# A change to a kernel

A Trainium2 kernel in raw Bass. Each change is traced through the code before it is run; then its result is given, and at the end why.

## The inputs

From the reference program:

~~~python
D_MODEL = 1024
BATCH = 1
SEQ = 1024
DEPTH = 1
DEC_BATCH = 8
DEC_SEQ = 1
PAST_LEN = 8192
PAGE_SIZE = 128
EPS = 1e-6
POOL_GROUPS = 4
POOL_IN = D_MODEL // 2
POOL_GC = POOL_IN // POOL_GROUPS
POOL_OUT_GC = D_MODEL // POOL_GROUPS
POOL_WINDOWS = (2, 4, 8, 16)
POOL_HIST = max(POOL_WINDOWS) - 1
RET_HEADS = 4
RET_DK = D_MODEL // 8
RET_DV = D_MODEL // RET_HEADS
RET_CHUNK = 128
ROPE_BASE = 10000.0
N_GROUPS = 4
EXPERTS_PER_GROUP = 8
N_EXPERTS = N_GROUPS * EXPERTS_PER_GROUP
TOP_K_EXPERT = 2
D_EXPERT = D_MODEL // 4
MOE_BLOCK = 128
QK_W = RET_HEADS * RET_DK
V_W = RET_HEADS * RET_DV
IN_SPLITS = (POOL_IN, POOL_IN + QK_W, POOL_IN + 2 * QK_W, POOL_IN + 2 * QK_W + V_W, POOL_IN + 2 * QK_W + V_W + D_MODEL)
IN_WIDTH = POOL_IN + 2 * QK_W + V_W + 2 * D_MODEL
kernel_name = 'hybrid_pool_retention_hmoe_step'
_drawn_inputs = setup_inputs
def setup_inputs(seed: int = 0) -> dict:
    key = jax.random.key(seed)
    ks = jax.random.split(key, 18)
    def nrm(k, shape, scale):
        return jax.random.normal(k, shape, jnp.float32) * scale
    return {
        'x_prompt': nrm(ks[0], (BATCH, SEQ, D_MODEL), 1.0),
        'x_sample': nrm(ks[1], (DEC_BATCH, DEC_SEQ, D_MODEL), 1.0),
        'state_pool': nrm(ks[2], (DEPTH, DEC_BATCH, POOL_HIST, POOL_IN), 1.0),
        'state_ret': nrm(ks[3], (DEPTH, DEC_BATCH, RET_HEADS, RET_DK, RET_DV), 0.5),
        'g_mix': 1.0 + nrm(ks[4], (DEPTH, D_MODEL), 0.05),
        'w_in': nrm(ks[5], (DEPTH, D_MODEL, IN_WIDTH), D_MODEL ** -0.5),
        'w_pool': nrm(ks[6], (DEPTH, POOL_GROUPS, POOL_GC, POOL_OUT_GC), POOL_GC ** -0.5),
        'pool_scale': 1.0 + nrm(ks[7], (DEPTH, D_MODEL), 0.1),
        'ret_gn': 1.0 + nrm(ks[8], (DEPTH, D_MODEL), 0.05),
        'w_out': nrm(ks[9], (DEPTH, D_MODEL, D_MODEL), D_MODEL ** -0.5),
        'g_ffn': 1.0 + nrm(ks[10], (DEPTH, D_MODEL), 0.05),
        'w_grp': nrm(ks[11], (DEPTH, D_MODEL, N_GROUPS), D_MODEL ** -0.5),
        'w_exp': nrm(ks[12], (DEPTH, D_MODEL, N_GROUPS, EXPERTS_PER_GROUP), D_MODEL ** -0.5),
        'w1': nrm(ks[13], (DEPTH, N_EXPERTS, D_MODEL, D_EXPERT), D_MODEL ** -0.5),
        'w3': nrm(ks[14], (DEPTH, N_EXPERTS, D_MODEL, D_EXPERT), D_MODEL ** -0.5),
        'w2': nrm(ks[15], (DEPTH, N_EXPERTS, D_EXPERT, D_MODEL), D_EXPERT ** -0.5),
        'g_final': 1.0 + nrm(ks[16], (D_MODEL,), 0.05),
    }
def setup_inputs(seed=0):
    import zlib
    import numpy as np
    out = dict(_drawn_inputs(seed))
    spreads = {}
    factors = {}
    for name, (base, spread) in spreads.items():
        noise = np.random.default_rng([zlib.crc32(name.encode()), seed]).standard_normal(out[name].shape)
        drawn = base * np.exp(spread * noise) if base else spread * noise
        out[name] = __import__('jax').numpy.asarray(drawn.astype(out[name].dtype))
    for name, factor in factors.items():
        out[name] = (out[name] * factor).astype(out[name].dtype)
    return out
~~~

## The kernel

This version passes the check below. Parts that the changes do not touch are left out, as marked.

~~~python
from contextlib import ExitStack
import numpy as np
import concourse.bass as bass
from concourse import mybir
F32 = mybir.dt.float32
F32R = mybir.dt.float32r
BF16 = mybir.dt.bfloat16
I32 = mybir.dt.int32
ALU = mybir.AluOpType
ACT = mybir.ActivationFunctionType
AX = mybir.AxisListType.X
P = 128
D = 1024
KT = D // P
SEQ, NB, NTOK = 1024, 8, 1032
NT = 9
CH = SEQ // P
TC = NTOK // 3
H = 4
DV = 256
EPS = 1e-6
HIST = 15
SPAN = HIST + SEQ + 16 * NB
# ... lines 24 to 105 left out
def newton_rsqrt(steps, eng, x, y, half, t, rounds=3):
    steps.do(eng.tensor_scalar(half, x, -0.5, None, ALU.mult))
    for r in range(rounds):
# ... lines 109 to 111 left out
        last = eng.tensor_tensor(y, y, t, ALU.mult)
# ... lines 113 to 115 left out
NEWTON = 12
# ... lines 117 to 125 left out
def step_kernel(nc, x_prompt, x_sample, state_pool, state_ret, g_mix, w_in, w_pool, pool_scale, ret_gn,
# ... lines 127 to 135 left out
    with ExitStack() as ctx:
        def sem(name):
            return ctx.enter_context(nc.semaphore(name))
        banks = [ctx.enter_context(nc.psum_tensor(f"bank{i}", [P, 512], F32)) for i in range(8)]
# ... lines 140 to 144 left out
        small = whole.place("small", [P, 96], F32)
# ... lines 146 to 167 left out
        state = rb.place("state", [P, DV], F32)
        sst = [rb.place(f"sample_state{i}", [P, 2, DV], F32) for i in range(2)]
# ... lines 170 to 187 left out
        ks = nc.alloc_sbuf_tensor_at("ks", [P, P], F32R, offset=rb.where["kz0"])
# ... lines 189 to 272 left out
        STAT, MEAN, VAR, GUESS, HALF, TMP, NOW, GCOL, EPSC, GFCOL = 48, 54, 55, 56, 57, 58, 60, 72, 80, 84
# ... lines 274 to 278 left out
        def root_of_means(act, a, b):
            return act.activation(small[:, MS + a:MS + b], small[:, SS + a:SS + b], ACT.Sqrt,
                                  bias=small[:, EPSC:EPSC + 1])
# ... lines 282 to 284 left out
        HC0 = 2 * P + 16
        def head_tab(h, a, n):
            return hc[:, bass.ds(h, 1), a:a + n].rearrange("p a b -> p (a b)")
# ... lines 288 to 290 left out
        def head_col(j):
            return small[:, NOW + j:NOW + j + 1]
# ... lines 293 to 298 left out
        ss_in = [sem(f"sample_state_in{i}") for i in range(2)]
        ss_out = [sem(f"sample_state_out{i}") for i in range(2)]
        st_out, u_out, fixed_out = sem("state_out"), sem("u_out"), sem("fixed_out")
# ... lines 302 to 313 left out
        by_pe = {n: sem(n) for n in (
            "xt_mm", "g_col_mm", "uqk_mm", "g_mm", "v_mm", "kt_mm", "sc_mm", "o_mm", "kv_mm", "skv_mm", "so_mm",
# ... lines 316 to 318 left out
        by_act = {n: sem(n) for n in (
            "sq_done", "h_hi", "w_hi", "u_ev", "hist_ev", "ut_ev", "kz_ev", "v_ev", "sig_done",
# ... lines 321 to 323 left out
        by_dve = {n: sem(n) for n in (
            "zeroed", "normed", "g_col", "now_ready", "h_lo", "w_lo", "qk_ev", "wp_ready", "pool_ready", "scm_done", "qx_done",
            "state_new", "rstd_done", "o_used", "on_ready", "pg_ready", "kblk_done", "gates_sum", "s_upd",
# ... lines 327 to 333 left out
        S = {**by_pe, **by_act, **by_dve, **by_pool, **by_sp}
# ... lines 335 to 340 left out
        def after(n):
            return max(n, 0) + 1 if isinstance(n, int) else n + 1
        def carried(eng, who):
            eng.sem_inc(carrier[who], 1)
        block = ctx.enter_context(nc.Block())
        def piece(q, h):
            if q < 6:
                j, k = q // 2, 4 * (q % 2)
                col = (0, 512, 1024)[j] + h * P
                return w_in[:, k:k + 4, bass.ds(col, P)], [w[:, j, k:k + 4, :] for w in wuqk], (4, P)
            j, k = (q - 6) // 4, 2 * ((q - 6) % 4)
            col = (1536, 2560, 3584)[j] + h * DV
            return w_in[:, k:k + 2, bass.ds(col, DV)], [w[:, j, k:k + 2, :] for w in wvg], (2, DV)
        def load_piece(eng, q, h, n):
            eng.wait_ge(S["w_lo"], after(n - 2))
# ... lines 356 to 361 left out
        def row_tile(buf, t):
            return buf[:, t, :] if isinstance(t, int) else buf[:, bass.ds(t, 1), :].rearrange("p a n -> p (a n)")
        WOUT0 = 18 * H
        def load_wout(eng, q):
            eng.wait_ge(S["w_lo"], after(WOUT0 + q - 2))
# ... lines 367 to 371 left out
        def round_wout_rest(act, ks):
            for k in ks:
                act.wait_ge(wo_in[k - 3], 16)
                act.activation(wo[k][0][:, :], wo_raw[k - 3][:, :], ACT.Copy).then_inc(S["w_hi"], 1)
        def low_wout_rest(dve, i):
            for k in (3 + i,) if i < 3 else (6, 7):
                dve.wait_ge(S["w_hi"], after(WOUT0 + 6 + k - 2))
                dve.tensor_tensor(wo[k][1][:, :], wo_raw[k - 3][:, :], wo[k][0][:, :], ALU.subtract)\
                    .then_inc(S["w_lo"], 1)
        def wout_half(q, which):
            return wo[q // 2][which][:, (q % 2) * 512:(q % 2 + 1) * 512]
        def round_wout(act, q):
            act.wait_ge(raw_in[q % 3], slot_count(H, q))
            act.activation(wout_half(q, 0), raw[q % 3][:, :], ACT.Copy).then_inc(S["w_hi"], 1)
        def low_wout(dve, q):
            dve.tensor_tensor(wout_half(q, 1), raw[q % 3][:, :], wout_half(q, 0), ALU.subtract)\
                .then_inc(S["w_lo"], 1)
        def of_expert(w, e):
            return w[0, e] if isinstance(e, int) else w[0, bass.ds(e, 1)].rearrange("a d f -> (a d) f")
# ... lines 391 to 399 left out
        def blocks(eng, step):
            for s in range(ROUND):
                step(s, s, 0)
            with eng.Fori(1, ROUNDS) as g:
# ... lines 404 to 417 left out
        def spilled(eng, step, build=None):
            eng.wait_ge(S["spill_known"], after(1))
            many = eng.value_load(spill[0:1, 2 * SPILL:2 * SPILL + 1], min_val=0, max_val=SPILL)
            with eng.If(many > 0):
# ... lines 422 to 424 left out
                with eng.Fori(0, SPILL) as i:
                    live = eng.value_load(spill[0:1, bass.ds(i, 1)], min_val=0, max_val=1)
# ... lines 427 to 438 left out
        def load_mixed(sp, t):
# ... lines 440 to 442 left out
            sp.wait_ge(mix_out[s], 16 * ((5 - s) * (H - 1) + 1) + 16 * (t // 2))
# ... lines 444 to 455 left out
        def first_loads_c(sp, i):
            if i == 0:
                sp.wait_ge(S["v_mm"], after(9 * H))
                load_mixed(sp, 0)
                load_wout_rest(sp)
            elif i == 1:
                sp.wait_ge(S["qk_ev"], after(6 * H))
                load_x(sp, 0)
                load_mixed(sp, 1)
            elif i == 3:
                load_mixed(sp, 2)
                load_x(sp, 1)
        def stage_c_sp(sp):
            sp.wait_ge(S["sum_done"], after(9 * H))
# ... lines 470 to 478 left out
            def weights(b, s, g):
                if is_first(b, 2):
                    sp.wait_ge(S["wo_used"], after(b + 1))
                elif is_first(b, 3):
                    sp.wait_ge(S["w_mm"], after(NT))
                elif is_first(b, 4):
# ... lines 485 to 487 left out
                else:
                    sp.wait_ge(S["up_used"], after(KT * (b - SLOTS + 1)))
                    if not isinstance(b, int):
                        carried(sp, "sp")
# ... lines 492 to 494 left out
                if not is_first(b, SLOTS + 1):
                    sp.wait_ge(S["down_used"], after(4 * (b - SLOTS)))
                    if not isinstance(b, int):
                        carried(sp, "sp")
# ... lines 499 to 503 left out
            def more(b, i):
                sp.wait_ge(S["down_used"], after(4 * b))
                carried(sp, "sp")
                e = sp.value_load(spill[0:1, bass.ds(i + SPILL, 1)], min_val=0, max_val=NE - 1)
# ... lines 508 to 520 left out
        def stage_c_act(act):
            act.wait_ge(S["v_mm"], after(9 * H))
# ... lines 523 to 535 left out
            def mean(t):
                act.wait_ge(S["x2_done"], after(2 * t + 2))
                act.wait_ge(S["sq2_done"], after(t))
                act.activation(junk_c[:, :], x2[:, t, :], ACT.Square, scale=D ** -0.5,
                               accum_out=small[:, SS + t:SS + t + 1]).then_inc(S["sq2_done"], 1)
# ... lines 541 to 581 left out
            def y_out_of_psum(b, s2):
# ... lines 583 to 587 left out
                for n in range(2):
                    if end:
                        act.wait_ge(S["down_used"], after(4 * b + 2 * n + 2))
                    act.activation(yb[s2][:, n * 512:(n + 1) * 512], banks[5 + n][:, :], ACT.Identity,
                                   scale=slot_w[:, bass.ds(b, 1)]).then_inc(S["y_ev"], 1)
# ... lines 593 to 622 left out
            act.activation(small[:, EPSC + 1:EPSC + 2], small[:, EPSC:EPSC + 1], ACT.Silu)
# ... lines 624 to 641 left out
            act.activation(small[:, EPSC + 1:EPSC + 2], small[:, EPSC:EPSC + 1], ACT.Sqrt)
            for n in range(NT):
# ... lines 644 to 646 left out
                act.activation(junk_f[r, :], x2[r, ORDER[n], :], ACT.Square, scale=D ** -0.5,
                               accum_out=small[r, SS + n:SS + n + 1]).then_inc(S["sq3_done"], 1)
# ... lines 649 to 652 left out
        def three(pe, out, lhs, rhs, first, last):
            pe.matmul(out, lhs[0], rhs[0], start=first, stop=False)
            pe.matmul(out, lhs[0], rhs[1], start=False, stop=False)
            return pe.matmul(out, lhs[1], rhs[0], start=False, stop=last)
        def stage_c_pe(pe, last_samples):
            pe.wait_ge(S["sig_done"], after(9 * H))
# ... lines 659 to 668 left out
            def out_product(t, ks):
                s = t % 2
                if ks[0] == 0:
                    pe.wait_ge(S["m_lo"], after(2 * t + 2))
                    pe.wait_ge(S["x2_done"], after(2 * (t - 1)))
                for k in ks:
                    if t == 0:
                        pe.wait_ge(S["w_lo"], after(WOUT0 + (2 * k + 2 if k < 3 else 4 + k)))
# ... lines 677 to 683 left out
                if ks[-1] == KT - 1:
# ... lines 685 to 716 left out
            def listing(t):
                pe.wait_ge(S["hot_done"], after(t + 1))
                for j in range(2):
                    for a in range(2):
                        mm = pe.matmul(banks[2][:, 0:NE], slot_hot[:, t, j, :], planes[:, t, a, j, :],
# ... lines 722 to 734 stand in the diff
            for t in range(1, NT):
                if t < CH:
                    mixed_over(t + 1)
                out_product(t, range(0, 1))
# ... lines 739 to 775 left out
            def up(b, slot, s2, ks=range(KT)):
                pe.wait_ge(S["a_done"], after(b - 1))
                out = banks[2 + s2][:, :].rearrange("p (j f) -> p j f", j=2)
                for k in ks:
# ... lines 780 to 841 left out
        def stage_c_dve(dve):
            steps = Steps(dve, steps_c)
            do = steps.do
# ... lines 845 to 855 left out
            def norm(t):
                s, rs = t % 2, small[:, RS + t:RS + t + 1]
                dve.wait_ge(S["root2_done"], after(t + 1))
                do(rsqrt_columns(steps, dve, *(small[:, at + t:at + t + 1] for at in (SS, MS, HX, RS, TX))))
# ... lines 860 to 865 left out
            def fold_router():
                dve.wait_ge(S["gf_mm"], after(1))
                do(dve.tensor_copy(small[:, GFCOL:GFCOL + KT], banks[7][:, 0:KT]))
                dve.tensor_tensor(wr[:, :, :], wr[:, :, :], along(small[:, GFCOL:GFCOL + KT], 36), ALU.mult)\
# ... lines 870 to 875 left out
            def picks(t):
# ... lines 877 to 885 left out
                do(dve.tensor_reduce(le, wide[:, :].rearrange("p (g e) -> p e g", g=4), AX, ALU.add))
                do(first_of(le, m1, eq8, rev8, rank, hots[:, 0:8]))
                do(dve.scalar_tensor_tensor(out=le2, in0=hots[:, 0:8], scalar=-3e38, in1=le, op0=ALU.mult, op1=ALU.add))
# ... lines 889 to 895 left out
                dve.tensor_tensor(both_b[:, t, :], chosen[:, 2 * t, :], chosen[:, 2 * t + 1, :], ALU.add)\
# ... lines 897 to 903 left out
                else:
                    dve.wait_ge(S["before_done"], after(t))
                    dve.tensor_tensor(before_b[:, t + 1, :], before_b[:, t, :], both_b[:, t, :], ALU.add)\
                        .then_inc(S["before_done"], 1)
            def places(t):
# ... lines 909 to 913 left out
                do(dve.tensor_reduce(pos[:, 2 * t:2 * t + 2], tmp_pos[:, :, :], AX, ALU.add))
# ... lines 915 to 917 left out
            def add_x(t):
# ... lines 919 to 921 left out
                for n in range(2):
                    half = slice(n * 512, (n + 1) * 512)
                    dve.tensor_tensor(x2[:, t, half], banks[4 - 2 * s + n][:, :], xr[s][:, half], ALU.add)\
                        .then_inc(S["x2_done"], 1)
            dve.wait_ge(S["on_ready"], after(9 * H))
# ... lines 927 to 944 left out
            do(dve.tensor_scalar(idx_pair[:, 0:NE], banks[2][:, 0:NE], 4096.0, None, ALU.add))
            do(dve.tensor_scalar(idx_tok[:, 0:NE], idx_pair[:, 0:NE], 1, None, ALU.logical_shift_right))
            dve.sem_inc(S["routed"], 1)
            rs_all = small[:, RS:RS + NT]
# ... lines 949 to 952 left out
            def pair_weights():
                total, pg, e12 = vec[:, 2, :], vec[:, 7, :], vec[:, 6, :]
                dve.wait_ge(S["exp_done"], after(2))
                dve.tensor_reduce(pg, e4[:, :, :], AX, ALU.add)
                do(dve.tensor_scalar(total, e12, 1.0, None, ALU.add))
# ... lines 958 to 974 left out
            def slot_weights():
                dve.wait_ge(S["list_mm"], after(2))
                dve.tensor_reduce(slot_w[:, 0:NE], banks[7][:, 0:3 * NE].rearrange("p (a e) -> p e a", a=3), AX, ALU.add)\
# ... lines 978 to 1030 left out
            st.do(dve.tensor_reduce(ov_vec[:, 0, 0:1], ov_wide[:, :, :].rearrange("p e k -> p (e k)"), AX, ALU.add))
            dve.tensor_copy(spill[:, 2 * SPILL:2 * SPILL + 1], ov_vec[:, 0, 0:1]).then_inc(S["spill_known"], 1)
            def spill_list():
                ov, ovend, ovstart = (ov_vec[:, i, 0:NE] for i in (1, 2, 3))
                q, rem, blk = (ov_vec[:, i, 0:2 * NT] for i in (4, 5, 6))
                st.do(dve.tensor_reduce(ov, ov_wide[:, :, :], AX, ALU.add))
                st.do(dve.tensor_tensor_scan(ovend, misc[:, ONES:ONES + NE], ov, 0.0, ALU.mult, ALU.add))
# ... lines 1038 to 1040 left out
                st.do(dve.tensor_reduce(q, ov_t8[:, :, :], AX, ALU.add))
                st.do(dve.scalar_tensor_tensor(out=rem, in0=q, scalar=-128.0, in1=pos[:, :], op0=ALU.mult, op1=ALU.add))
# ... lines 1043 to 1046 left out
                st.do(dve.tensor_reduce(blk, ov_tmp[:, :, :], AX, ALU.add))
                st.do(dve.tensor_tensor(blk, blk, q, ALU.add))
# ... lines 1049 to 1062 left out
                st.do(dve.tensor_reduce(ov, ov_w[:, :, :], AX, ALU.add) if NE == SPILL else
                      dve.tensor_reduce(ov[:, 0:SPILL], ov_w[:, :, :], AX, ALU.add))
# ... lines 1065 to 1068 left out
                st.do(dve.tensor_reduce(slot_w[:, NE:NBLK], banks[0][:, 3 * SPILL:6 * SPILL]
                                        .rearrange("p (a e) -> p e a", a=3), AX, ALU.add))
                st.do(dve.tensor_scalar(gap, banks[0][:, 0:SPILL], -4096.0, 4096.0, ALU.mult, ALU.add))
                st.do(dve.tensor_scalar(pair, banks[0][:, 2 * SPILL:3 * SPILL], 2.0 * P, None, ALU.mult))
                st.do(dve.tensor_tensor(pair, pair, banks[0][:, SPILL:2 * SPILL], ALU.add))
                st.do(dve.tensor_tensor(idx_pair[:, NE:NBLK], gap, pair, ALU.add))
# ... lines 1075 to 1086 left out
            def scale_rows(n):
                r, t = rows_of(n), ORDER[n]
                for half in halves_of(n):
                    dve.scalar_tensor_tensor(out=x2[r, t, half], in0=x2[r, t, half], scalar=small[r, RS + n:RS + n + 1],
# ... lines 1091 to 1093 left out
            for kind, n in TAIL:
                if kind == "norm":
                    a, b = NORM_GROUPS[n]
                    dve.wait_ge(S["root3_done"], after(n + 1))
                    many.do(rsqrt_columns(many, dve, *(small[:, at + a:at + b] for at in (SS, MS, HX, RS, TX))))
                else:
                    scale_rows(n)
        def stage_c_pool(pool):
# ... lines 1102 to 1114 left out
            def gather(b, slot, used, index):
                if not is_first(b, SLOTS):
                    pool.wait_ge(xg_in[slot], 16 * (used - 1))
                    carried(pool, "pool")
                    pool.wait_ge(S["xt2_mm"], after(2 * (b - SLOTS + 1)))
                    carried(pool, "pool")
                elif is_first(b, SLOTS) and slot == SLOTS - 1:
                    pool.wait_ge(x2_out, 16 * NT)
                pool.tensor_copy(index[:, :], idx_tok[:, bass.ds(b, 1)]).then_inc(S["icol_done"], 1)
                pool.wait_ge(S["icol_done"], after(b + 1))
                carried(pool, "pool")
                pool.indirect_dma_start(
                    out=xg[slot][:, :], out_offset=None, in_=h2_d,
                    in_offset=bass.IndirectOffsetOnAxis(ap=index[:, :], axis=0),
                    bounds_check=NTOK - 1, oob_is_err=False).then_inc(xg_in[slot], 16)
            def scatter(b, s2, index):
                if is_first(b, 1):
                    pool.wait_ge(x2_out, 16 * NT)
                else:
                    pool.wait_ge(sum_out, 16 * b)
                    carried(pool, "pool")
                pool.wait_ge(S["y_ev"], after(2 * b + 2))
                carried(pool, "pool")
                pool.indirect_dma_start(
                    out=sum_d, out_offset=bass.IndirectOffsetOnAxis(ap=index[:, :], axis=0),
                    in_=yb[s2][:, :], in_offset=None,
                    bounds_check=NTOK - 1, oob_is_err=False, compute_op=ALU.add).then_inc(sum_out, 16)
# ... lines 1142 to 1148 left out
            def more(b, i):
                pool.wait_ge(S["xt2_mm"], after(2 * b))
                carried(pool, "pool")
                pool.wait_ge(sum_out, 16 * b)
                carried(pool, "pool")
# ... lines 1154 to 1156 left out
                carried(pool, "pool")
# ... lines 1158 to 1161 left out
        def _(sp):
# ... lines 1163 to 1191 left out
            def states(d, h, g):
                return d[0, 2 * g:2 * g + 2, bass.ds(h, 1)].rearrange("b a d v -> d (b a) v")
            def store_states(h, g):
                sp.wait_ge(S["s_upd"], after(4 * h + g + 1))
                carried(sp, "sp")
                sp.dma_start(states(ret_s, h, g), sst[g % 2][:, :, :]).then_inc(ss_out[g % 2], 16)
            def load_states(h, g):
                if g >= 2:
                    sp.wait_ge(S["so_mm"], after(4 * h + g - 1))
                    carried(sp, "sp")
                    sp.wait_ge(ss_out[g % 2], 32 * h + 16)
                    carried(sp, "sp")
# ... lines 1204 to 1214 stand in the diff
                store_states(h, 3)
                for s, v in ((ss_out[0], 32), (ss_out[1], 32), (st_out, 16), (u_out, 32)):
                    sp.wait_ge(s, v * h + v)
                    carried(sp, "sp")
                sp.sem_inc(S["head_stored"], 1)
            def head(h, first, last):
                if not first:
# ... lines 1222 to 1224 left out
                    tail(h - 1, pieces)
                    sp.wait_ge(S["o_mm"], after(8 * h))
                    carried(sp, "sp")
                sp.dma_start(hist[0:NB * HIST, :], state_pool[0].rearrange("b r c -> (b r) c")
                             [:, bass.ds(h * P, P)]).then_inc(misc_in, 16)
                if not first:
                    sp.wait_ge(S["wp_ready"], after(h))
                    carried(sp, "sp")
                sp.dma_start(wp_raw[:, :], w_pool[0, bass.ds(h, 1)].rearrange("a c d -> (a c) d"))\
                    .then_inc(misc_in, 16)
                sp.dma_start(ps_b[:, :], pool_scale[0:1, bass.ds(h * DV, DV)].to_broadcast([P, DV]))\
# ... lines 1236 to 1242 left out
                if not first:
                    sp.wait_ge(S["so_mm"], after(4 * h))
                    carried(sp, "sp")
                for g in range(2):
                    load_states(h, g)
                sp.wait_ge(S["ut_ev"], after(h + 1))
                carried(sp, "sp")
# ... lines 1250 to 1259 stand in the diff
            head(H - 1, False, True)
            tail(H - 1, lambda i: first_loads_c(sp, i))
            sp.wait_ge(fixed_out, 16)
            stage_c_sp(sp)
# ... lines 1264 to 1276 left out
        def _(act):
            begin(act, by_act)
            act.wait_ge(S["zeroed"], after(1))
            act.activation(small[:, TX:TX + 1], small[:, SS:SS + 1], ACT.Sqrt).then_inc(S["sq_done"], 1)
            def square(t):
                act.wait_ge(rows_in[t], 32 if t == CH else 16)
                act.wait_ge(S["sq_done"], after(t + 1))
                act.activation(junk_a[:, :], xall[:, t, :], ACT.Square, scale=D ** -0.5,
                               accum_out=small[:, SS + t:SS + t + 1]).then_inc(S["sq_done"], 1)
            def high_group(g, ks):
                at = group_cols(g)
                for k in ks:
                    act.wait_ge(S["xt_mm"], after(KT * g + k + 1))
                    act.activation(hT[0][:, k, at], turned(g, k)[:, 0:at.stop - at.start], ACT.Identity,
                                   scale=small[:, GCOL + k:GCOL + k + 1]).then_inc(S["h_hi"], 1)
# ... lines 1292 to 1311 left out
            def between_u(n):
# ... lines 1313 to 1317 left out
                elif n == 1:
# ... lines 1319 to 1326 left out
            def head(h, first, last):
                act.wait_ge(S["v_mm"], after(9 * h))
                for n in range(3):
                    if first:
# ... lines 1331 to 1347 left out
                for q in range(16 if first else 15, 18):
                    round_piece(act, q, h, None)
                act.wait_ge(S["ht_mm"], after(h + 1))
                tail = line[0][:, HIST + SEQ:SPAN].rearrange("p (b s) -> p b s", s=16)
                act.activation(tail[:, :, 0:HIST], banks[4][:, 0:NB * HIST].rearrange("p (b s) -> p b s", b=NB),
# ... lines 1353 to 1357 left out
                act.wait_ge(S["now_ready"], after(h + 1))
                for c in range(NT):
# ... lines 1360 to 1364 left out
                    if c < CH:
                        act.activation(kz[c % 2][:, :], banks[4][:, 0:P], ACT.Identity, scale=head_col(0))\
                            .then_inc(S["kz_ev"], 1)
                    else:
                        act.activation(ks[:, :], banks[4][:, 0:P], ACT.Copy, scale=P ** -0.5).then_inc(S["kz_ev"], 1)
# ... lines 1370 to 1376 left out
                    act.wait_ge(S["v_mm"], after(9 * h + c + 1))
                    if c < 2:
                        act.wait_ge(S["so_mm"], after(4 * h))
                    else:
                        act.wait_ge(S["kv_mm"], after(8 * h + c - 1))
                    if c < CH:
                        act.activation(vb[c % 2][:, :], banks[2 + c % 2][:, 0:DV], ACT.Copy).then_inc(S["v_ev"], 1)
                        act.wait_ge(S["on_ready"], after(9 * h + c - 1))
                        act.activation(sg[c % 2][:, :], banks[(9 + c) % 2][:, :], ACT.Sigmoid)\
                            .then_inc(S["sig_done"], 1)
                    else:
                        act.activation(vs[64:P, :], banks[2][64:P, 0:DV], ACT.Copy)
                        act.activation(vs[32:64, :], banks[2][64:Q3, 0:DV], ACT.Copy).then_inc(S["v_ev"], 1)
                        act.wait_ge(S["gates_sum"], after(h + 1))
                        act.activation(sg[0][Q3:P, :], sg[0][Q3:P, :], ACT.Sigmoid).then_inc(S["sig_done"], 1)
            head(0, True, False)
            with act.Fori(1, H - 1) as h:
                head(h, False, False)
            head(H - 1, False, True)
            stage_c_act(act)
        @block.tensor
        def _(pe):
# ... lines 1399 to 1401 left out
            def h_over(g):
                for ks in (range(0, 6), range(6, KT)):
                    for t in range(3 * g, 3 * g + 3) if g < 2 else (CH, 6, 7):
                        if ks[0] == 0:
                            pe.wait_ge(S["normed"], after((t if g < 2 else CH) + 1))
                        at = (t % 3) * P if t < CH else 2 * P - (P - NB)
                        for k in ks:
# ... lines 1409 to 1412 left out
            def attend_samples(h, n):
                def grow(g):
                    pe.wait_ge(S["s_upd"], after(4 * h + g - 1))
                    for i in range(2):
                        mm = pe.matmul(banks[2 + g % 2][:, i * DV:(i + 1) * DV], kblk[:, 2 * g + i, :], vs[:, :],
                                       start=True, stop=True)
                    mm.then_inc(S["skv_mm"], 1)
                def read(g):
                    pe.wait_ge(S["s_upd"], after(4 * h + g + 1))
                    for i in range(2):
                        b = 2 * g + i
# ... lines 1424 to 1441 stand in the diff
                        h_over(i // 2)
                    if i == 0:
                        pe.wait_ge(S["g_col"], after(1))
                    elif i >= 2:
# ... lines 1446 to 1448 left out
                    for k in range(KT):
                        if tc == 0 and k % 4 == 0:
                            pe.wait_ge(S["w_lo"], after(2 * j + k // 4 + 1))
# ... lines 1452 to 1460 left out
            def head(h, first):
                if first:
                    first_products()
                for n in range(9 if not first else 0):
# ... lines 1465 to 1468 left out
                    elif n < 5:
# ... lines 1470 to 1472 left out
                    if tc == 0:
                        pe.wait_ge(S["w_lo"], after(18 * h + 2 * (j + 1)))
# ... lines 1475 to 1479 left out
                    if n == 5:
                        pe.wait_ge(misc_in, 48 * h + 48)
                        pe.wait_ge(S["kz_ev"], after(9 * h))
# ... lines 1483 to 1489 left out
                def before(c):
                    pe.wait_ge(S["kz_ev"], after(9 * h + c))
                    at = c * P
                    if c == CH:
                        pe.wait_ge(S["scm_done"], after(8 * h + 8))
                        pe.transpose(banks[4][:, 0:P], kw[:, :], ident).then_inc(S["kt_mm"], 1)
                        return
                    pe.transpose(banks[4][:, 0:P], kT[:, at:at + P], ident).then_inc(S["kt_mm"], 1)
                    if c == 0:
                        pe.wait_ge(S["ut_ev"], after(h + 1))
                        pe.wait_ge(S["qk_ev"], after(6 * h + 6))
# ... lines 1501 to 1513 stand in the diff
                    if c == CH:
                        gates = gates[:, :].rearrange("p (a n) -> p a n", a=2)
                        for k in range(KT):
                            x = hs[:, HSTEP * k:HSTEP * k + P]
                            for wi in range(2):
                                first, last = k == 0 and wi == 0, k == KT - 1 and wi == 1
                                g = pe.matmul(gates, x, wvg[wi][:, 1:3, k, :], start=first, stop=last)
                                m = pe.matmul(v[:, 0:DV], x, wvg[wi][:, 0, k, :], start=first, stop=last)
                        g.then_inc(S["g_mm"], 1)
                        m.then_inc(S["v_mm"], 1)
# ... lines 1524 to 1537 stand in the diff
                    pe.wait_ge(S["pool_ready"], after(h + 1))
                    pe.matmul(banks[6][:, DV:2 * DV], line[1][:, HIST + c * P:HIST + (c + 1) * P], wp[:, :],
                              start=True, stop=True)
                    pe.wait_ge(S["scm_done"], after(8 * h + c + 1))
                    pe.wait_ge(S["v_ev"], after(9 * h + c + 1))
                    o = pe.matmul(banks[6][:, 0:DV], scm[s][:, :], vb[s][:, :], start=True, stop=(c == 0))
                    if c > 0:
                        pe.wait_ge(S["qx_done"], after(7 * h + c))
                        pe.wait_ge(S["state_new"], after(8 * h + c))
                        o = pe.matmul(banks[6][:, 0:DV], qx[s][:, :], state[:, :], start=False, stop=True)
                    o.then_inc(S["o_mm"], 1)
                    pe.wait_ge(S["kz_ev"], after(9 * h + c + 1))
                    pe.wait_ge(S["state_new"], after(8 * h + c))
                    pe.matmul(banks[7][:, 0:DV], kz[s][:, :], vb[s][:, :], start=True, stop=True)\
                        .then_inc(S["kv_mm"], 1)
# ... lines 1553 to 1565 stand in the diff
            _, (hi, lo), (k, w) = piece(q, 0)
            dve.tensor_tensor(lo, raw[q % 3][:, :].rearrange("p (k n) -> p k n", k=k), hi, ALU.subtract)\
                .then_inc(S["w_lo"], 1)
        def low_in_place(dve, q):
            j, k = (q - 6) // 4, 2 * ((q - 6) % 4)
            dve.tensor_tensor(wvg[1][:, j, k:k + 2, :], wvg_raw[:, j, k:k + 2, :], wvg[0][:, j, k:k + 2, :],
                              ALU.subtract).then_inc(S["w_lo"], 1)
        @block.vector
        def _(dve):
            begin(dve, by_dve)
            steps = Steps(dve, steps_dve)
            steps.do(dve.memset(line[0][:, 0:HIST], 0.0))
            steps.do(dve.memset(ps32[:, :], 0.0))
            steps.do(dve.memset(small[:, :], 1.0))
            steps.do(dve.memset(small[:, EPSC:EPSC + 1], EPS))
            front = Steps(dve, steps_front)
            dve.sem_inc(S["zeroed"], 1)
            def normalise(a, b, roots):
                dve.wait_ge(S["root_done"], after(roots))
                front.do(rsqrt_columns(front, dve, *(small[:, at + a:at + b] for at in (SS, MS, HX, RS, TX))))
                for t in range(a, b):
                    dve.tensor_scalar(xall[:, t, :], xall[:, t, :], small[:, RS + t:RS + t + 1], None, ALU.mult)\
                        .then_inc(S["normed"], 1)
            def low_group(g, ks):
                at = group_cols(g)
                for k in ks:
                    dve.wait_ge(S["h_hi"], after(KT * g + k + 1))
                    dve.scalar_tensor_tensor(out=hT[1][:, k, at], in0=turned(g, k)[:, 0:at.stop - at.start],
                                             scalar=small[:, GCOL + k:GCOL + k + 1], in1=hT[0][:, k, at],
# ... lines 1595 to 1599 left out
            dve.tensor_copy(small[:, GCOL:GCOL + KT], banks[0][:, 0:KT]).then_inc(S["g_col"], 1)
# ... lines 1601 to 1613 left out
            before_heads = steps.n
            def between_qk(n):
# ... lines 1616 to 1618 left out
                elif n == 2:
# ... lines 1620 to 1623 left out
                elif n > 2:
                    for q in ((7, 8, 9), (10, 11, 12, 13, 14, 15), (16, 17))[n - 3]:
                        low_first(q)
            per_head, per_tail = 167, 5 + NEWTON
            def finish(h, c):
                r = slice(0 if c < CH else Q3, P)
                s = c % 2
                if c < CH:
                    dve.wait_ge(S["o_mm"], after(8 * h + c + 1))
                else:
                    dve.wait_ge(S["so_mm"], after(4 * h + 4))
                dve.wait_ge(S["sig_done"], after(9 * h + c + 1))
                dve.wait_ge(S["sum_done"], after(9 * h + c))
                o = banks[6][r, 0:DV]
                dve.tensor_tensor(pgate[r, :], banks[6][r, DV:2 * DV], sg[s][r, 0:DV], ALU.mult)\
                    .then_inc(S["pg_ready"], 1)
                steps.do(dve.bn_stats(small[r, STAT:STAT + 6], o))
                carried(dve, "dve")
                steps.do(dve.bn_aggr(small[r, MEAN:MEAN + 2], small[r, STAT:STAT + 6]))
                steps.do(dve.tensor_scalar(small[r, VAR:VAR + 1], small[r, VAR:VAR + 1], EPS, None, ALU.add))
                steps.do(rsqrt_guess(steps, dve, small[r, VAR:VAR + 1], small[r, GUESS:GUESS + 1], bits[r, 9:10]))
            def finish_rest(h, c):
# ... lines 1646 to 1648 left out
                newton_rsqrt(steps, dve, small[r, VAR:VAR + 1], small[r, GUESS:GUESS + 1], small[r, HALF:HALF + 1],
                             small[r, TMP:TMP + 1]).then_inc(S["rstd_done"], 1)
                dve.wait_ge(S["rstd_done"], after(9 * h + c + 1))
                dve.tensor_scalar(onorm[r, :], o, small[r, MEAN:MEAN + 1], small[r, GUESS:GUESS + 1],
                                  ALU.subtract, ALU.mult).then_inc(S["o_used"], 1)
# ... lines 1654 to 1671 stand in the diff
                    steps.n = per_tail
                else:
                    def lows(g):
# ... lines 1675 to 1686 stand in the diff
                        if n > 3:
                            between_qk(n - 3)
                        i, j, tc = [(i, j, tc) for i, (j, tc) in enumerate(FIRST) if j > 0][n - 3]
                    dve.wait_ge(S["uqk_mm"], after(9 * h + i + 1))
                    dve.wait_ge(S["qk_ev"], after(6 * h + n - 3))
                    bank, dst = banks[i % 2], (qT, kT)[j - 1]
                    at = slice(tc * TC, (tc + 1) * TC)
                    dve.tensor_tensor(dst[:, at], bank[:, 0:TC], cs[:, 0, at], ALU.mult)
# ... lines 1695 to 1701 stand in the diff
                def scores(c):
                    dve.wait_ge(S["sc_mm"], after(8 * h + c + 1))
                    if c > 1:
                        dve.wait_ge(S["o_mm"], after(8 * h + c - 1))
                    dve.tensor_tensor(scm[c % 2][:, :], banks[5][:, 0:P], head_tab(h, 0, P), ALU.mult)\
                        .then_inc(S["scm_done"], 1)
                    if c > 0:
                        dve.tensor_tensor(qx[c % 2][:, :], qT[:, c * P:(c + 1) * P], head_tab(h, P, P), ALU.mult)\
                            .then_inc(S["qx_done"], 1)
                def pool_means():
# ... lines 1712 to 1714 left out
                    steps.do(dve.tensor_tensor(a[:, 1:SPAN], u[:, 1:SPAN], u[:, 0:SPAN - 1], ALU.add))
                    for level, (src, dst, lo, gap) in enumerate(((a, b, 3, 2), (b, a, 7, 4), (a, b, 15, 8))):
                        steps.do(dve.scalar_tensor_tensor(
                            out=dst[:, lo:SPAN], in0=src[:, lo - gap:SPAN - gap], scalar=head_col(4 + level),
                            in1=src[:, lo:SPAN], op0=ALU.mult, op1=ALU.add))
                    steps.do(dve.tensor_tensor(b[:, HIST:HIST + 16], b[:, HIST:HIST + 16],
                                               head_tab(h, 2 * P, 16), ALU.mult))
                    steps.do(dve.scalar_tensor_tensor(
                        out=a[:, HIST:SPAN], in0=b[:, HIST:SPAN], scalar=head_col(3), in1=u[:, HIST:SPAN],
                        op0=ALU.mult, op1=ALU.subtract))
                    dve.tensor_copy(ps32[:, 24:32], a[:, HIST + SEQ + HIST:SPAN:16]).then_inc(S["pool_ready"], 1)
                def grow_state(c):
                    dve.wait_ge(S["kv_mm"], after(8 * h + c + 1))
                    if c == 0:
                        dve.wait_ge(S["head_stored"], after(h))
                        ins = dve.tensor_copy(state[:, :], banks[7][:, 0:DV])
                    else:
                        dve.wait_ge(S["state_new"], after(8 * h + c))
                        ins = dve.scalar_tensor_tensor(out=state[:, :], in0=state[:, :], scalar=head_col(1),
                                                       in1=banks[7][:, 0:DV], op0=ALU.mult, op1=ALU.add)
                    ins.then_inc(S["state_new"], 1)
                for c in range(NT):
# ... lines 1737 to 1749 left out
                    if c == CH:
                        dve.wait_ge(S["kz_ev"], after(9 * h + 9))
                        steps.do(dve.scalar_tensor_tensor(out=ks[32:64, :], in0=banks[4][32:64, 0:P], scalar=P ** -0.5,
                                                          in1=ks[32:64, :], op0=ALU.mult, op1=ALU.subtract))
                        dve.tensor_tensor(kblk[:, :, :], ks[:, :].unsqueeze(1).to_broadcast([P, NB, P]),
# ... lines 1755 to 1757 left out
                        dve.wait_ge(S["g_mm"], after(9 * h + 9))
                        steps.do(dve.tensor_copy(sg[0][Q3:P, :], banks[1][64:Q3, :]))
# ... lines 1760 to 1762 left out
                        dve.tensor_tensor(sg[0][Q3:P, :], sg[0][Q3:P, :], banks[1][Q3:P, :], ALU.add)\
                            .then_inc(S["gates_sum"], 1)
                    if c > 0:
                        grow_state(c - 1)
                        finish(h, c - 1)
                        finish_rest(h, c - 1)
                assert steps.n == per_head, steps.n
            head(0, True, False)
            with dve.Fori(1, H - 1) as h:
                head(h, False, False)
            head(H - 1, False, True)
            steps.round_(before_heads - per_tail, H, per_head)
            def lows(g):
# ... lines 1776 to 1782 stand in the diff
        def _(pool):
            begin(pool, by_pool)
            pool.wait_ge(gains_in, 16)
            def head(h):
                for c in range(NT + 1):
                    if c < NT:
                        s = c % 2
                        pool.wait_ge(S["sig_done"], after(9 * h + c + 1))
                        carried(pool, "pool")
                        pool.tensor_tensor(sgn[s], sgn[s], gn_b[:, bass.ds(h * DV, DV)],
                                           ALU.mult).then_inc(S["sgn_done"], 1)
                    if c == 0:
                        continue
                    c1 = c - 1
                    s = c1 % 2
                    pool.wait_ge(S["on_ready"], after(9 * h + c1 + 1))
                    carried(pool, "pool")
                    if c1 >= 2:
                        pool.wait_ge(mix_out[s], 16 * ((5 - s) * h + (c1 - 2) // 2 + 1))
                        carried(pool, "pool")
                    pool.tensor_tensor(mixed[s][:, :], onorm[:, :], pgate[:, :], ALU.add).then_inc(S["sum_done"], 1)
                    pool.wait_ge(S["sum_done"], after(9 * h + c1 + 1))
                    carried(pool, "pool")
                    if c1 < CH:
                        dst, src = mixed_d[c1 * P:(c1 + 1) * P, bass.ds(h * DV, DV)], mixed[s][:, :]
                    else:
                        dst, src = mixed_d[SEQ:NTOK, bass.ds(h * DV, DV)], mixed[s][120:P, :]
                    pool.dma_start(dst, src).then_inc(mix_out[s], 16)
                for s in range(2):
                    pool.wait_ge(mix_out[s], 16 * (5 - s) * (h + 1))
                    carried(pool, "pool")
            with pool.Fori(0, H) as h:
# ... lines 1815 to 1818 left out
_OUTS = [(1, SEQ, D), (NB, 1, D), (1, 1, HIST, 512), (1, 1, H, P, DV), (1, NB, HIST, 512), (1, NB, H, P, DV)]
# ... lines 1820 to 1837 left out
~~~

## The check

Each version is built for the chip and then run in the instruction-level simulator with its race detector on. The run must end, and the outputs must be finite and agree with the reference within bounds. A version can fail by a data race, a semaphore race, a deadlock, NaN or inf, wrong values, a read of memory that it has not written, or a refusal by the build. The simulator fills memory that was never written with NaN and refuses most reads of bytes that still belong to an earlier tile. The race detector takes semaphore waits and drains, with what follows from them, as order. Queue order serves between TensorE's matmuls and transposes, except in the row-tile case below; on another engine it does not order a compute instruction's write after an earlier compute instruction's read, whatever the distance. It also counts as data races, when nothing orders them, two engines on one PSUM bank and 32-partition quadrant, reads included; two matmuls from different row tiles of one tiling mode into one bank and quadrant; and two Pool instructions in which different Q7 cores both read or both write the same 16 partitions, the cores being counted from each operand's start partition. A wait on an engine's compute instruction covers its earlier compute instructions. Most reads of SBUF or PSUM bytes last written under another tensor's name are refused, padding included.

## Change 1, to the kernel above

~~~diff
--- before.py
+++ after.py
@@ -722,13 +722,13 @@
                                        start=(t + j + a == 0), stop=(t == CH and j + a == 2))
                 if t == CH:
                     mm.then_inc(S["list_mm"], 1)
-            last_samples(0)
+            last_samples(1)
             mixed_over(0)
-            last_samples(1)
+            last_samples(3)
             pe.wait_ge(S["kz_ev"], after(9 * H))
             pe.wait_ge(S["scm_done"], after(8 * H))
             out_product(0, range(3))
-            for n in range(2, 5):
+            for n in range(4, 7):
                 last_samples(n)
             mixed_over(1)
             out_product(0, range(3, KT))
@@ -1204,11 +1204,15 @@
                 sp.dma_start(sst[g % 2][:, :, :], states(state_ret, h, g)).then_inc(ss_in[g % 2], 16)
             def tail(h, between):
                 between(0)
+                sp.wait_ge(S["state_new"], after(8 * h + 8))
+                carried(sp, "sp")
+                sp.dma_start(ret_p[0, 0, bass.ds(h, 1)].rearrange("a d v -> (a d) v"), state[:, :])\
+                    .then_inc(st_out, 16)
+                between(1)
                 store_states(h, 0)
-                between(1)
                 store_states(h, 1)
+                between(2)
                 load_states(h, 2)
-                between(2)
                 load_states(h, 3)
                 between(3)
                 store_states(h, 2)
@@ -1250,10 +1254,6 @@
                 sp.dma_start(pool_p[0, 0, :, bass.ds(h * P, P)], uout[P - HIST:P, 0, :]).then_inc(u_out, 16)
                 sp.dma_start(pool_s[0, :, HIST - 1:HIST, bass.ds(h * P, P)].rearrange("b a c -> (b a) c"),
                              uout[15:P:16, 1, :]).then_inc(u_out, 16)
-                sp.wait_ge(S["state_new"], after(8 * h + 8))
-                carried(sp, "sp")
-                sp.dma_start(ret_p[0, 0, bass.ds(h, 1)].rearrange("a d v -> (a d) v"), state[:, :])\
-                    .then_inc(st_out, 16)
             head(0, True, False)
             with sp.Fori(1, H - 1) as h:
                 head(h, False, False)
@@ -1424,18 +1424,18 @@
                         mm = pe.matmul(banks[6][Q3:P, 0:DV], qm[:, b, :], sst[g % 2][:, i, :],
                                        start=(b == 0), stop=(b == NB - 1))
                     mm.then_inc(S["so_mm"], 1)
-                if n == 0:
+                if n == 1:
                     pe.wait_ge(S["kblk_done"], after(h + 1))
                     pe.wait_ge(S["v_ev"], after(9 * h + 9))
                     grow(0)
                     grow(1)
-                elif n <= 4:
-                    if n == 1:
+                elif 3 <= n <= 6:
+                    if n == 3:
                         pe.wait_ge(S["o_used"], after(9 * h + 8))
                         pe.matmul(banks[6][Q3:P, DV:2 * DV], ps32[:, :], wp[:, :], start=True, stop=True)
-                    read(n - 1)
-                    if n <= 2:
-                        grow(n + 1)
+                    read(n - 3)
+                    if n <= 4:
+                        grow(n - 1)
             def first_products():
                 for i, (j, tc) in enumerate(FIRST):
                     if i in (0, 2, 4):
@@ -1501,13 +1501,15 @@
                     pe.wait_ge(S["scm_done"], after(8 * h + c))
                     pe.matmul(banks[5][:, 0:P], kT[:, at:at + P], qT[:, at:at + P], start=True, stop=True)\
                         .then_inc(S["sc_mm"], 1)
-                def project(c):
-                    if c == 0:
-                        pe.wait_ge(S["w_lo"], after(18 * h + 18))
-                    if c >= 2:
+                def project(c, ks=range(KT)):
+                    if ks[0] > 0:
+                        pass
+                    elif c >= 2:
                         pe.wait_ge(S["sig_done"], after(9 * h + c - 1))
                         pe.wait_ge(S["v_ev"], after(9 * h + c - 1))
                     else:
+                        if c == 0:
+                            pe.wait_ge(S["w_lo"], after(18 * h + 18))
                         pe.wait_ge(S["s_upd"], after(4 * h))
                         pe.wait_ge(S["qk_ev"], after(6 * h + 5 + c))
                     gates, v = banks[(9 + c) % 2], banks[2 + c % 2]
@@ -1524,14 +1526,15 @@
                         return
                     at = c * P
                     gates = gates[:, :].rearrange("p (a n) -> p a n", a=2)
-                    for k in range(KT):
+                    for k in ks:
                         x = [t[:, k, at:at + P] for t in hT]
                         for xi, wi in ((0, 0), (0, 1), (1, 0)):
                             first, last = k == 0 and xi + wi == 0, k == KT - 1 and xi == 1
                             g = pe.matmul(gates, x[xi], wvg[wi][:, 1:3, k, :], start=first, stop=last)
                             m = pe.matmul(v[:, 0:DV], x[xi], wvg[wi][:, 0, k, :], start=first, stop=last)
-                    g.then_inc(S["g_mm"], 1)
-                    m.then_inc(S["v_mm"], 1)
+                    if ks[-1] == KT - 1:
+                        g.then_inc(S["g_mm"], 1)
+                        m.then_inc(S["v_mm"], 1)
                 def attend(c):
                     s = c % 2
                     pe.wait_ge(S["o_used"], after(9 * h + c))
@@ -1553,13 +1556,18 @@
                 for c in range(NT):
                     if c == 0:
                         project(0)
-                    before(c)
-                    if c > 0:
+                        before(0)
+                    elif c == 1:
+                        project(1, range(0, 4))
+                        before(1)
+                        project(1, range(4, KT))
+                        attend(0)
+                    else:
+                        before(c)
                         project(c)
-                    if c > 0:
                         attend(c - 1)
             head(0, True)
-            with pe.Fori(1, H) as h:
+            for h in range(1, H):
                 head(h, False)
             stage_c_pe(pe, lambda n: attend_samples(H - 1, n))
         def low_piece(dve, q):
@@ -1654,18 +1662,13 @@
                 dve.wait_ge(S["o_used"], after(9 * h + c + 1))
                 dve.wait_ge(S["sgn_done"], after(9 * h + c + 1))
                 dve.tensor_tensor(onorm[r, :], onorm[r, :], sgn[s][r], ALU.mult).then_inc(S["on_ready"], 1)
-            def tail(h, between):
-                n = steps.n
-                for g in range(4):
-                    dve.wait_ge(S["skv_mm"], after(4 * h + g + 1))
-                    dve.wait_ge(ss_in[g % 2], 32 * h + 16 * (g // 2) + 16)
-                    dve.scalar_tensor_tensor(
-                        out=sst[g % 2][:, :, :], in0=sst[g % 2][:, :, :], scalar=head_col(2),
-                        in1=banks[2 + g % 2][:, :].rearrange("p (a n) -> p a n", a=2), op0=ALU.mult, op1=ALU.add)\
-                        .then_inc(S["s_upd"], 1)
-                    between(g)
-                finish(h, CH)
-                assert steps.n - n == per_tail - NEWTON, steps.n - n
+            def update(h, g):
+                dve.wait_ge(S["skv_mm"], after(4 * h + g + 1))
+                dve.wait_ge(ss_in[g % 2], 32 * h + 16 * (g // 2) + 16)
+                dve.scalar_tensor_tensor(
+                    out=sst[g % 2][:, :, :], in0=sst[g % 2][:, :, :], scalar=head_col(2),
+                    in1=banks[2 + g % 2][:, :].rearrange("p (a n) -> p a n", a=2), op0=ALU.mult, op1=ALU.add)\
+                    .then_inc(S["s_upd"], 1)
             def head(h, first, last):
                 steps.round_(before_heads - per_tail, h, per_head)
                 if first:
@@ -1675,12 +1678,18 @@
                         for q in range(6 + 3 * g, 9 + 3 * g):
                             dve.wait_ge(S["w_hi"], after(18 * h + q + 1))
                             low_piece(dve, q)
-                    tail(h - 1, lows)
-                dve.wait_ge(S["kz_ev"], after(9 * h))
-                dve.wait_ge(S["s_upd"], after(4 * h))
+                    lows(0)
+                    update(h - 1, 0)
+                    update(h - 1, 1)
+                    lows(1)
+                    lows(2)
+                def now_columns():
+                    dve.wait_ge(S["kz_ev"], after(9 * h))
+                    dve.wait_ge(S["s_upd"], after(4 * h))
+                    dve.tensor_copy(small[:, NOW:NOW + 8], head_tab(h, HC0, 8)).then_inc(S["now_ready"], 1)
                 if first:
                     between_qk(0)
-                dve.tensor_copy(small[:, NOW:NOW + 8], head_tab(h, HC0, 8)).then_inc(S["now_ready"], 1)
+                    now_columns()
                 for n in range(3, 9):
                     i, j, tc = n, n // 3, n % 3
                     if first:
@@ -1695,7 +1704,16 @@
                     dve.tensor_tensor(rot[0:64, :], bank[64:P, 0:TC], cs[64:P, 1, at], ALU.mult)
                     steps.do(dve.tensor_tensor(rot[64:P, :], bank[0:64, 0:TC], cs[0:64, 1, at], ALU.mult))
                     dve.tensor_tensor(dst[:, at], dst[:, at], rot[:, :], ALU.add).then_inc(S["qk_ev"], 1)
-                    if n == 3 and not first:
+                    if first:
+                        continue
+                    if n in (3, 4):
+                        update(h - 1, n - 1)
+                    elif n == 5:
+                        lows(3)
+                    elif n == 6:
+                        finish(h - 1, CH)
+                        now_columns()
+                    elif n == 7:
                         finish_rest(h - 1, CH)
                 dve.wait_ge(misc_in, 48 * h + 48)
                 dve.tensor_tensor(wp[:, :], wp_raw[:, :], ps_b[:, :], ALU.mult).then_inc(S["wp_ready"], 1)
@@ -1776,7 +1794,10 @@
                 low_wout_rest(dve, g)
                 if g == 0:
                     low_mixed(dve, 0)
-            tail(H - 1, lows)
+            for g in range(4):
+                update(H - 1, g)
+                lows(g)
+            finish(H - 1, CH)
             finish_rest(H - 1, CH)
             stage_c_dve(dve)
         @block.gpsimd
~~~

### Trace

1. The hunks in order.
 - Stage C PE: sample calls are renumbered 1, 3, 4–6.
 - SP `tail`: the `ret_p` store moves in from `head`; the `between` calls, `store_states` and `load_states` are reordered (`state`, `sst`, `st_out`, `ss_out`).
 - `attend_samples`: grow(0) and grow(1) at n=1; reads at n=3..6; grow(2) and grow(3) at n=3 and 4 (banks 2, 3, 6).
 - `project` gains `ks`, and project(1) is split around before(1).
 - PE's `Fori` becomes a Python loop.
 - DVE: `tail` becomes `update`. Updates 2 and 3 move behind evictions n=3 and 4, lows(3) behind n=5, `finish(h-1, CH)` and the `NOW` copy behind n=6, and `finish_rest(h-1, CH)` from n=3 to n=7.
 - The DVE end is spelled out.

2. SP `tail`. The state store waits `state_new` after(8h+8), and `grow_state(7)` gives that in head h. The next head's first state write waits `head_stored` after(h+1), incremented after SP waits `st_out` 16h+16. `state` is safe.

3. Is there a cycle through load 2? For h=1 the old head is 0.
 - DVE does lows(0), update 0, update 1, lows(1), lows(2). Updates 0 and 1 need `skv_mm` 1 and 2 from PE's sample step n=1, plus the first two loads.
 - SP stores 0 and 1 on `s_upd` 1 and 2, then load 2 waits `so_mm` after(1), which is read(0) at n=3. Read(0) needs `s_upd` 1, already given.
 - grow(2) at n=3 waits `s_upd` 1, and grow(3) at n=4 waits `s_upd` 2. Load 3 waits `so_mm` 2, from n=4.
 - Update 2 follows eviction n=3, and update 3 follows eviction n=4. Neither needs a later PE product. No cycle shows.

4. Does PE's `pe.wait_ge(misc_in, 48 * h + 48)` at n=5 close a cycle? Those loads follow SP's whole tail, including store 3 on `s_upd` 4. Update 3 needs grow(3) and load 3, both fed at PE n=4. The exact place of the sample call inside the loop is left out, but a call before or after product 4 still comes ahead of that n=5 wait. `wp_ready` after(h) belongs to the previous head. Lows(3) needs pieces 15–17 rounded. ACT does this before its `ht_mm` wait, and SP's load of them needs only lows up to 14, if `pieces` loads them in threes; its body is left out. No cycle is found.

5. `NOW` columns. Updates 2 and 3 of head h-1 read `head_col(2)` at n=3 and 4. The copy that replaces the columns comes at n=6, and ACT reads `head_col(0)` only after `now_ready` h+1. The old values last long enough.

6. Bank 6. Reads 0–3 write rows from Q3 after `o_used` 9h'+8 (h' = h-1). attend(0) of head h waits `o_used` after(9h), which `finish_rest(h-1, CH)` gives at n=7. `finish` waits `so_mm` 4h'+4, from read(3) at PE n=6. Product 7 is independent of both. This closes.

7. `wp`. The sample matmul at n=3 reads it. DVE rewrites it after eviction n=8, whose `uqk_mm` 9h+9 wait covers earlier PE work. `vs` and `kblk` are last read by grow(3) at n=4, before the new head's rewrites. Splitting project(1) leaves banks 0 and 3 open while before(1) uses banks 4 and 5, so no accumulation group is disturbed.

8. `sg[0]`. Who reads the c=8 gates of head h-1? `finish` reads `sg[0][r, 0:DV]`. Pool multiplies `sgn[0]` in place after `sig_done` 9h'+9. `finish_rest` ends with `dve.tensor_tensor(onorm[r, :], onorm[r, :], sgn[s][r], ALU.mult).then_inc(S["on_ready"], 1)`, s=0. The definition of `sgn` is left out, but Pool waits on ACT's sigmoid before changing it and then calls `sgn_done`. It is therefore the second half of `sg`, the half that no DVE `pgate` reads.

9. Who overwrites it? In head h, at c=0, ACT runs `act.activation(sg[c % 2][:, :], banks[(9 + c) % 2][:, :], ACT.Sigmoid)` over all partitions and both halves of `sg[0]`. Just before it stands `act.wait_ge(S["on_ready"], after(9 * h + c - 1))`. With h=1, c=0 that is after(8): eight `on_ready` increments, c=0..7 of head 0. The c=8 read is the ninth. This wait does not cover it.

10. Does another wait cover it? ACT also waits `now_ready` h+1, `v_mm` after(9h+1) and `so_mm` after(4h).
 - `now_ready` is now given at n=6. It covers `finish` but not `finish_rest`, which is a step later.
 - `so_mm` is PE's read(3), with no tie to `finish_rest`.
 - `v_mm` 9h+1 comes from project(0), which waits `w_lo` 18h+18 (lows(3), n=5), `s_upd` 4h and `qk_ev` after(6h+5).

11. Which eviction gives `qk_ev` 6h+5? Evictions n=3..8 give 1..6, so the fifth is n=7. In DVE's order the increment on `dve.tensor_tensor(dst[:, at], dst[:, at], rot[:, :], ALU.add).then_inc(S["qk_ev"], 1)` precedes `elif n == 7: finish_rest(h - 1, CH)`. The chain ends one operation before the Newton rounds and the `sgn` read. In the old code `finish_rest` stood at n=3, before `qk_ev` 6h+2, so 6h+5 covered it. Pool's in-place multiply had the same cover, through the `sgn_done` wait.

12. Could before(0) add the order? PE issues project(0) first, and the c=0 transpose gives `kt_mm` before the wait on `qk_ev` 6h+6. Neither increment that ACT needs comes after `qk_ev` 6h+6. on_ready 9h is first demanded by ACT at c=1. Lines 1360–1364 and 1370–1376 are left out, and a further wait there is not shown. ScalarE and VectorE have separate instruction streams, which the Trainium skill's overview page says synchronize only through semaphores. Project(0)'s length makes the bad timing unlikely, but length is not order.

13. The remaining places. Stage C: load 3 needs read(1), behind `out_product(0, range(3))`. That needs `m_lo` 2 and the first `w_lo` counts, given in `lows(0)` or earlier, and `lows(0)` comes right after update 0. The end of DVE keeps the old order, and no later head reuses `sg[0]` there.

14. Forecast. Slot counts, bank reuse and the SP chain hold on the printed lines. The one fault is the lost order between the c=8 `sgn[0]` access of head h-1 (DVE read) and ACT's c=0 sigmoid into `sg[0]` in head h, first met at h=1. A detector that counts only waits should report a data race, whatever the timing. Values would probably be right.

Verdict before the run: it fails with a data race (chance of passing: 14 in 100).

### Result

The version failed with a data race.

~~~text
RaceCondition: Single-core race (core 0)
WRITE(sg0_84) without proper synchronization with prior op READ(sg0_84) which is DVE instruction #373, but this WRITE is only synchronized with DVE instructions through #358.
Prior Instruction I-10154 : DVE TensorTensor wait:S[sgn_done]>=R[DVE_tmp_10045] out=[dt.float32@onorm_90_set+24576:[[256, 32], [1, 256]]] in=[dt.float32@onorm_90_set+24576:[[256, 32], [1, 256]], dt.float32@sg0_84_set+49408:[[512, 32], [1, 256]]] op=AluOpType.mult  update:S[on_ready]++1
Current Instruction I-1429 : ACT Activation wait:S[on_ready]>=R[Activation_tmp_1348] out=[dt.float32@sg0_84_set:[[512, 128], [1, 512]]] in=[dt.float32@bank1_set:[[512, 128], [1, 512]], 0, 1, 0] func=ActivationFunctionType.Sigmoid  update:S[sig_done]++1
~~~

## Trying a fix

Steps 8 to 11 found this fault: ACT I-1429 overwrites `sg0_84` while DVE I-10154 (#373), the `sgn` multiply, may still be reading it, because ACT is ordered only through DVE #358. The repair makes ACT's c=0 wait demand `on_ready` 9h, which also covers Pool's multiply.

~~~diff
--- before.py
+++ after.py
@@ -1382,5 +1382,5 @@
                     if c < CH:
                         act.activation(vb[c % 2][:, :], banks[2 + c % 2][:, 0:DV], ACT.Copy).then_inc(S["v_ev"], 1)
-                        act.wait_ge(S["on_ready"], after(9 * h + c - 1))
+                        act.wait_ge(S["on_ready"], after(9 * h + max(c - 1, 0)))
                         act.activation(sg[c % 2][:, :], banks[(9 + c) % 2][:, :], ACT.Sigmoid)\
                             .then_inc(S["sig_done"], 1)
~~~

At c=0 the sigmoid now waits for the ninth `on_ready` of the old head. DVE gives it at n=7 after `sgn_done`, so the read and Pool's write are both ordered. On the printed lines `finish_rest` needs nothing from ACT's new c=0 sigmoid, so no cycle appears. From c=1 on, the counts stay the same. The risk is a second race that the first one hid, likely in the reordered SP tail or in stage C, whose buffers are mostly left out. Chance of passing: 77 in 100.

The patched version passed the check.

The run confirms that the c=0 wait supplies the missing order and that no second race or deadlock stood behind it in the simulator; the patched version was not run on a chip. The patch cures the fault. It gives up only the overlap of the old head's `finish_rest` with ACT's c=0 sigmoid and with what follows that sigmoid in ACT's stream, and it keeps all of change 1. Moving `finish_rest(h - 1, CH)` ahead of the n=7 `qk_ev` increment would also put the read back under `qk_ev` 6h+5; that was not run. The SP tail and stage C, named as risks, were not tested alone.

## Why change 1 failed

Between compute instructions of two engines, as here, a direct wait has to count the last use of the bytes, or another wait has to cover it. ACT's count at c=0 was one short in the passing kernel too. There `finish_rest(h - 1, CH)` ran before `qk_ev` 6h+2, so the order came indirectly.

On a chip the order is missing too: the Trainium skill's overview page says engines synchronize only through semaphores. Whether `project(0)` always lasts long enough is not run.

The trace in hindsight. Steps 9 to 11 decided it. Step 8 inferred from a left-out definition that `sgn` is the second half of `sg`; the message's tensor name and offset settle that. Step 12 left open a further ACT wait in the left-out lines; the message shows none that helps. Steps 4 and 13 leaned on unprinted bodies such as `pieces`; the patched version, which changes only one wait, supports their finding of no deadlock in the simulator. Step 6's "Product 7 is independent of both" was not fully printed.

To carry over. When an operation is moved later behind an increment on its own engine, list every access elsewhere that was ordered after it only through that increment, and check whether its direct wait, or another wait, still covers the last use of the bytes. Check this where a loop starts over too: here the last use was the last tile of the previous head, and the wait was the one at c=0.
